# A change to a kernel

A Trainium2 kernel in Tile. Each change is traced through the code before it is run; then its result is given, and at the end why.

## The inputs

From the reference program:

~~~python
D_MODEL = 1024
BATCH = 1
SEQ = 512
DEPTH = 1
GRID_W = 64
CTX_LEN = 256
RET_W = D_MODEL // 2
RET_HEADS = 4
RET_HEAD_DIM = RET_W // RET_HEADS
RET_CHUNK = 128
ROPE_BASE = 10000.0
ROPE_FREQS = RET_HEAD_DIM // 4
FNET_W = D_MODEL // 4
FNET_GROUPS = 4
FNET_GROUP_DIM = FNET_W // FNET_GROUPS
GMLP_W = D_MODEL // 4
GMLP_GROUPS = 4
GMLP_GROUP_DIM = GMLP_W // GMLP_GROUPS
GMLP_CHUNK = 128
N_BRANCH = 3
D_FF = 4 * D_MODEL
EPS = 1e-6
IN_W = 4 * RET_W + FNET_W + 2 * GMLP_W + N_BRANCH * D_MODEL
IN_SPLITS = (RET_W, 2 * RET_W, 3 * RET_W, 4 * RET_W, 4 * RET_W + FNET_W,
             4 * RET_W + FNET_W + GMLP_W, 4 * RET_W + FNET_W + 2 * GMLP_W)
kernel_name = "hybrid_retention_fourier_sgu_prefix_dit"
_first_inputs = setup_inputs
_narrow_inputs = setup_inputs
~~~

The reference program's inputs, by name, type and shape:

~~~text
x: float32 [1, 512, 1024]
c: float32 [1, 1024]
ctx: float32 [1, 256, 1024]
c_ctx: float32 [1024]
w_mod: float32 [1, 1024, 6144]
b_mod: float32 [1, 6144]
g_pre_mix: float32 [1, 1024]
g_post_mix: float32 [1, 1024]
g_pre_mlp: float32 [1, 1024]
g_post_mlp: float32 [1, 1024]
w_in: float32 [1, 1024, 5888]
ret_decay_logit: float32 [1, 2, 4]
sgu_w_s: float32 [1, 4, 128, 128]
sgu_b_s: float32 [1, 4, 128]
sgu_norm: float32 [1, 256]
w_branch_a: float32 [1, 512, 1024]
w_branch_b: float32 [1, 256, 1024]
w_branch_c: float32 [1, 256, 1024]
w_out: float32 [1, 1024, 1024]
w_up: float32 [1, 1024, 4096]
w_down: float32 [1, 4096, 1024]
~~~

## The kernel

This version passes the check below.

~~~python
from contextlib import ExitStack
import numpy as np
import concourse.bass as bass
import concourse.tile as tile
from concourse import mybir
from concourse._compat import with_exitstack
F32 = mybir.dt.float32
F32R = mybir.dt.float32r
BF16 = mybir.dt.bfloat16
F16 = mybir.dt.float16
AF = mybir.ActivationFunctionType
ALU = mybir.AluOpType
AX = mybir.AxisListType
P = 128
D = 1024
KT = D // P
L = 512
LC = 256
H = 4
HD = 128
EPS = 1e-6
@with_exitstack
def kernel_body(ctx: ExitStack, tc: tile.TileContext, i: dict, out: bass.AP):
    nc = tc.nc
    V, S, PE, G = nc.vector, nc.scalar, nc.tensor, nc.gpsimd
    const = ctx.enter_context(tc.tile_pool(name="const", bufs=1))
    slot_pool = ctx.enter_context(tc.tile_pool(name="slots", bufs=28))
    aux_pool = ctx.enter_context(tc.tile_pool(name="aux", bufs=9))
    raw_pool = ctx.enter_context(tc.tile_pool(name="raw", bufs=3))
    hi_pool = ctx.enter_context(tc.tile_pool(name="whi", bufs=3))
    lo_pool = ctx.enter_context(tc.tile_pool(name="wlo", bufs=3))
    work = ctx.enter_context(tc.tile_pool(name="work", bufs=5))
    small = ctx.enter_context(tc.tile_pool(name="small", bufs=1))
    psum = ctx.enter_context(tc.tile_pool(name="psum", bufs=8, space=bass.MemoryType.PSUM))
    def slot(shape, dt, name):
        return slot_pool.tile(shape, dt, name=name, tag="s")
    def aux(shape, dt, name):
        return aux_pool.tile(shape, dt, name=name, tag="a")
    def bank(name="ps"):
        return psum.tile([P, 512], F32, name=name, tag="ps")
    def tmp(name, n=512):
        return work.tile([P, n], F32, name=name, tag="t")
    def f32(ap):
        return ap.bitcast(F32)
    ctx.enter_context(tc.manual_schedule(engines={mybir.EngineType.PE, mybir.EngineType.SP}))
    plan = ([("kq", k) for k in range(KT)] + [("u", 0), ("u", 1), ("vs", 0), ("vs", 1), ("f", 0), ("f", 1)]
            + [("gate", 0)] + [("v", a) for a in range(4)] + [("gate", 1)] + [("dft_l", a) for a in range(4)] + [("gate", 2)]
            + [("v", a) for a in range(4, 8)] + [("k", a) for a in range(4)])
    for h in range(H):
        plan += [("g", h), ("gate", 3 + 2 * h), ("gate", 4 + 2 * h)]
    for n in range(11, 24):
        plan += [("gate", n)] + ([("out", n - 16)] if 16 <= n < 20 else [])
    plan += [("abc", m) for m in range(KT)] + [("out", m) for m in range(4, KT)]
    plan += [("upr", k) for k in range(KT)] + [("up", KT + m) for m in range(KT)]
    for q in range(1, 4):
        plan += [("down", KT * (q - 1) + m) for m in range(KT)]
        plan += [("up", KT * (q + 1) + m) for m in range(KT)] if q < 3 else []
    plan += [("down", 24 + m) for m in range(KT)]
    index = {key: n for n, key in enumerate(plan)}
    place = {("out", m): aux for m in range(4)}
    place[("out", 7)] = slot
    place.update({("upr", k): aux if 2 <= k <= 5 else slot for k in range(KT)})
    place.update({("down", 24 + m): slot for m in range(6)})
    source = {"kq": "w_kq", "u": "w_u", "vs": "w_vs", "f": "w_f", "gate": "w_gate", "v": "w_v", "dft_l": "dft_l",
              "k": "w_k", "g": "w_g", "out": "w_out", "abc": "w_abc", "upr": "w_up0", "up": "w_up", "down": "w_down"}
    ready = {}
    fetched = [0]
    latest = [None]
    def fetch(later=False):
        key = plan[fetched[0]]
        fetched[0] += 1
        where = place.get(key)
        size = 516 if key[0] == "dft_l" else 1024
        raw = raw_pool.tile([P, size], F32, name="raw", tag="raw")
        nc.sync.dma_start(out=raw, in_=i[source[key[0]]][{"v": key[1] % 4, "up": key[1] - KT}.get(key[0], key[1])])
        hi = where([P, 1024], F32R, "rhi") if where else hi_pool.tile([P, size], F32R, name="whi", tag="whi")
        with tc.high_priority(offset=30):
            S.activation(out=hi, in_=raw, func=AF.Copy)
        lo = where([P, 1024], F32R, "rlo") if where else lo_pool.tile([P, size], F32R, name="wlo", tag="wlo")
        ready[key] = (hi, lo)
        rest = lambda: V.tensor_tensor(out=lo, in0=raw, in1=f32(hi), op=ALU.subtract)
        if later:
            return rest
        with tc.high_priority(offset=30):
            return rest()
    def prefetch(kind, n):
        while fetched[0] <= index[kind, n]:
            fetch()
    def chunk(kind, n, ahead=2):
        key = (kind, n)
        while fetched[0] < min(len(plan), index[key] + 1 + ahead):
            fetch()
        return ready.pop(key)
    def split(dst_hi, dst_lo, src):
        S.activation(out=dst_hi, in_=src, func=AF.Copy)
        V.tensor_tensor(out=dst_lo, in0=src, in1=f32(dst_hi), op=ALU.subtract)
    def mm3(ps, w, x, first, last):
        PE.matmul(ps, w[0], x[0], start=first, stop=False)
        PE.matmul(ps, w[0], x[1], start=False, stop=False)
        latest[0] = PE.matmul(ps, w[1], x[0], start=False, stop=last)
    def hl(t, sl=slice(None)):
        return t[:, 0, sl], t[:, 1, sl]
    def product(ps, w, xs_, sl=slice(None)):
        for k in range(KT):
            ks = slice(128 * k, 128 * k + 128)
            mm3(ps, (w[0][:, ks], w[1][:, ks]), hl(xs_[k], sl), k == 0, k == KT - 1)
    xs, wmod1 = [], []
    def load_x(a):
        t = slot([P, 2, L], F32, "x")
        nc.sync.dma_start(out=t, in_=i["xT"][:, 2 * a:2 * a + 2, :])
        xs.append(t)
    def xk(k):
        return xs[k // 2][:, k % 2, :]
    def load_wmod1(k, j):
        if j == 1:
            wmod1.append({})
        wmod1[k][j] = slot([P, D], F32, "wmod1")
        nc.sync.dma_start(out=wmod1[k][j], in_=i["w_modT"][j, k])
    ones = const.tile([P, P], F32, name="ones")
    G.memset(ones, 1.0)
    eps_c = const.tile([P, 1], F32, name="eps_c")
    G.memset(eps_c, EPS)
    eps_h = const.tile([P, 1], F32, name="eps_h")
    G.memset(eps_h, -0.5 * EPS)
    probe = const.tile([P, 1], F32, name="probe")
    prologue = tc.manual_schedule(engines={mybir.EngineType.DVE, mybir.EngineType.Activation, mybir.EngineType.Pool})
    prologue.__enter__()
    c8 = aux([8, 2 * P + KT], F32, "c8")
    nc.scalar.dma_start(out=c8, in_=i["c"])
    c8, sel = c8[:, 0:2 * P].rearrange("a (j p) -> a j p", j=2), c8[:, 2 * P:]
    vecs = const.tile([P, 10, KT], F32, name="vecs")
    nc.gpsimd.dma_start(out=vecs, in_=i["vecs"])
    xl = small.tile([P, 8], F32, name="xl")
    nc.gpsimd.dma_start(out=xl, in_=i["logit"])
    G_PRE, G_POST, G_PRE2, G_POST2 = range(6, 10)
    for a in range(4):
        load_x(a)
    load_wmod1(0, 1)
    load_wmod1(0, 0)
    def keep_warm(n):
        ps = bank("warm")
        for _ in range(n):
            PE.matmul(ps, ones, ones.unsqueeze(1).broadcast_to([P, 4, P]), start=True, stop=True)
    s8 = aux([8, 2, P], F32, "s8")
    def silu8():
        S.activation(out=s8, in_=c8, func=AF.Sigmoid)
        V.tensor_tensor(out=s8, in0=s8, in1=c8, op=ALU.mult)
    def spread(j):
        pbs = [bank(), bank()]
        for k in range(KT):
            PE.matmul(pbs[k // 4][:, 128 * (k % 4):128 * (k % 4) + 128], sel[:, k:k + 1].broadcast_to([KT, P]), s8[:, j],
                      start=True, stop=True)
        return pbs
    def keep(dst, pbs, hhs=range(2)):
        for hh in hhs:
            S.copy(out=dst[:, 512 * hh:512 * hh + 512], in_=pbs[hh])
    def rstd(sums, n, size, r, between=None):
        step = size // len(sums)
        r0, w, a = tmp("r0", size), tmp("w", size), tmp("a", size)
        cuts = [slice(step * e, step * e + step) for e in range(len(sums))]
        for sl, ss in zip(cuts, sums):
            S.activation(out=r0[:, sl], in_=ss, func=AF.Abs_reciprocal_sqrt, scale=1.0 / n, bias=eps_c)
            if between:
                S.activation(out=w[:, sl], in_=ss, func=AF.Identity, scale=-0.5 / n, bias=eps_h)
            else:
                V.tensor_scalar(out=w[:, sl], in0=ss, scalar1=-0.5 / n, scalar2=-0.5 * EPS, op0=ALU.mult, op1=ALU.add)
        for sl in cuts:
            S.activation(out=a[:, sl], in_=r0[:, sl], func=AF.Square)
        if between:
            between()
        for sl in cuts:
            V.tensor_tensor(out=a[:, sl], in0=a[:, sl], in1=w[:, sl], op=ALU.mult)
        for sl in cuts:
            V.scalar_tensor_tensor(out=r[:, sl], in0=a[:, sl], scalar=1.5, in1=r0[:, sl], op0=ALU.add, op1=ALU.mult)
    cb = const.tile([P, D], F32, name="cb")
    mod = const.tile([P, 6, KT], F32, name="mod")
    modc = const.tile([P, 2, KT], F32, name="modc")
    gs1 = const.tile([P, KT], F32, name="gs1")
    gs1c = const.tile([P, KT], F32, name="gs1c")
    def matvec(wt, cvec, bias_col, dst_col, keep=False):
        prod = work.tile([P, D], BF16, name="prod", tag="t") if keep else wt
        return V.tensor_tensor_reduce(out=prod, in0=wt, in1=cvec, scale=1.0, scalar=bias_col,
                               op0=ALU.mult, op1=ALU.add, accum_out=dst_col)
    def scale_col(dst, sc, g):
        V.scalar_tensor_tensor(out=dst, in0=sc, scalar=1.0, in1=g, op0=ALU.add, op1=ALU.mult)
    def scaled(xr, x, gs, r):
        V.scalar_tensor_tensor(out=xr, in0=x, scalar=gs, in1=r, op0=ALU.mult, op1=ALU.mult)
    def shifted(hi, lo, xr, sh):
        S.activation(out=hi, in_=xr, func=AF.Identity, bias=sh)
        return lambda: V.scalar_tensor_tensor(out=lo, in0=xr, scalar=sh, in1=f32(hi), op0=ALU.add, op1=ALU.subtract)
    def matvec1(k, j):
        matvec(wmod1[k][j], cb, vecs[:, j, k:k + 1], mod[:, j, k:k + 1], keep=True)
        if j == 1:
            scale_col(gs1[:, k:k + 1], mod[:, 1, k:k + 1], vecs[:, G_PRE, k:k + 1])
    S.activation(out=probe, in_=eps_c, func=AF.Sigmoid)
    ssx = [bank("ssx")[:, 0:256] for _ in range(2)]
    def x_squares(a):
        sq = aux([P, 2, L], F32, "sq")
        if a < 3:
            S.activation(out=sq[:, 0], in_=xs[a][:, 0], func=AF.Square)
            V.tensor_tensor(out=sq[:, 1], in0=xs[a][:, 1], in1=xs[a][:, 1], op=ALU.mult)
        else:
            S.activation(out=sq, in_=xs[a], func=AF.Square)
        V.tensor_tensor(out=sq[:, 0], in0=sq[:, 0], in1=sq[:, 1], op=ALU.add)
        for e in range(2):
            PE.matmul(ssx[e], ones, sq[:, 0, 256 * e:256 * e + 256], start=a == 0, stop=a == 3)
    keep_warm(3)
    silu8()
    pbs = spread(0)
    x_squares(0)
    S.activation(out=probe, in_=eps_c, func=AF.Abs_reciprocal_sqrt)
    x_squares(1)
    x_squares(2)
    keep(cb, pbs)
    x_squares(3)
    matvec1(0, 1)
    rx = aux([P, L], F32, "rx")
    rstd(ssx, D, L, rx, lambda: matvec1(0, 0))
    ccb = aux([P, D], F32, "ccb")
    pbc = spread(1)
    keep_warm(3)
    hs = []
    def scale_x(k, parts=1):
        xr = tmp("xr")
        for e in range(parts):
            sl = slice(L // parts * e, L // parts * (e + 1))
            scaled(xr[:, sl], xk(k)[:, sl], gs1[:, k:k + 1], rx[:, sl])
        return xr
    def make_h(k, xr, parts=1):
        h = slot([P, 2, L], F32R, "h")
        hs.append(h)
        cuts = [slice(L // parts * e, L // parts * (e + 1)) for e in range(parts)]
        rests = [shifted(h[:, 0, sl], h[:, 1, sl], xr[:, sl], mod[:, 0, k:k + 1]) for sl in cuts]
        return lambda: [rest() for rest in rests]
    lg = const.tile([P, 8], F32, name="lg")
    lgn = const.tile([P, 8], F32, name="lgn")
    def log_sigmoid():
        ax, y, z, z2, pp = (small.tile([P, 8], F32, name=f"ls{n}", tag=f"v{n}") for n in range(5))
        G.tensor_scalar(out=ax, in0=xl, scalar1=-1.0, scalar2=None, op0=ALU.mult)
        V.tensor_tensor(out=ax, in0=ax, in1=xl, op=ALU.max)
        yield
        S.activation(out=y, in_=ax, func=AF.Exp, scale=-1.0)
        yield
        V.tensor_scalar(out=z, in0=y, scalar1=2.0, scalar2=None, op0=ALU.add)
        V.reciprocal(out=z, in_=z)
        G.tensor_tensor(out=z, in0=z, in1=y, op=ALU.mult)
        G.tensor_tensor(out=z2, in0=z, in1=z, op=ALU.mult)
        G.tensor_scalar(out=pp, in0=z2, scalar1=1.0 / 23.0, scalar2=None, op0=ALU.mult)
        for n in range(21, 1, -2):
            G.tensor_scalar(out=pp, in0=pp, scalar1=1.0 / n, scalar2=None, op0=ALU.add)
            G.tensor_tensor(out=pp, in0=pp, in1=z2, op=ALU.mult)
        G.tensor_scalar(out=pp, in0=pp, scalar1=1.0, scalar2=None, op0=ALU.add)
        G.tensor_tensor(out=pp, in0=pp, in1=z, op=ALU.mult)
        G.tensor_scalar(out=pp, in0=pp, scalar1=-2.0, scalar2=None, op0=ALU.mult)
        G.tensor_scalar(out=xl, in0=xl, scalar1=0.0, scalar2=None, op0=ALU.min)
        G.tensor_tensor(out=lg, in0=xl, in1=pp, op=ALU.add)
        G.tensor_scalar(out=lgn, in0=lg, scalar1=-1.0, scalar2=None, op0=ALU.mult)
        yield
    steps = log_sigmoid()
    kq = [bank(f"kq{n}") for n in range(8)]
    low = fetch(later=True)
    keep(ccb, pbc, [0])
    xr = scale_x(0, 2)
    rest = make_h(0, xr, 2)
    keep(ccb, pbc, [1])
    for k in range(KT):
        if k == 0:
            low()
        rest()
        if k + 1 < KT:
            load_wmod1(k + 1, 1)
            load_wmod1(k + 1, 0)
            low = fetch(later=True)
            matvec1(k + 1, 1)
        w = ready.pop(("kq", k))
        if k < 7:
            for sub in range(3):
                for n in range(8):
                    PE.matmul(kq[n], w[sub % 2][:, 128 * n:128 * n + 128], hs[k][:, sub // 2],
                              start=k == 0 and sub == 0, stop=False)
        else:
            for n in range(8):
                sl = slice(128 * n, 128 * n + 128)
                mm3(kq[n], (w[0][:, sl], w[1][:, sl]), hl(hs[k]), False, k == KT - 1)
        if k + 1 < KT:
            matvec1(k + 1, 0)
            xr = scale_x(k + 1)
            rest = make_h(k + 1, xr)
            low()
        if k in (1, 3, 4):
            next(steps)
    last_split = fetch()
    prologue.__exit__(None, None, None)
    tabk = aux([P, 2, L], F32, "tabk")
    tabq = aux([P, 2, L], F32, "tabq")
    nc.sync.dma_start(out=tabk, in_=i["rope"][:, 0])
    nc.sync.dma_start(out=tabq, in_=i["rope"][:, 1])
    bg = [(j, k) for j in (2, 4, 3, 5) for k in range(KT)]
    loaded = []
    def background(n=1):
        for _ in range(n):
            if bg:
                j, k = bg.pop(0)
                t = raw_pool.tile([P, D], F32, name="wmod2", tag="wmod2", bufs=2)
                load = nc.gpsimd.dma_start(out=t, in_=i["w_modT"][j, k])
                tc.add_manual_dep(load.ins, latest[0].ins.name,
                                  mybir.DependencyInfo(mybir.DependencyClass.Sync, mybir.DependencyReason.DATA))
                loaded.append((t, j, k))
            if len(loaded) > 1 or (loaded and not bg):
                t, j, k = loaded.pop(0)
                matvec(t, cb, vecs[:, j, k:k + 1], mod[:, j, k:k + 1])
    kq_rot = [None] * H
    def rope(n):
        if n < H:
            kq_rot[n] = slot([P, 2, L], F32, "kq")
        table, dst, ps = (tabk, tabq)[n // H], kq_rot[n % H][:, n // H], kq[n]
        b = tmp("rb")
        with tc.high_priority(offset=60):
            V.tensor_tensor(out=dst, in0=ps, in1=table[:, 0], op=ALU.mult)
        S.copy(out=b[0:64], in_=ps[64:128])
        S.copy(out=b[64:128], in_=ps[0:64])
        V.tensor_tensor(out=b, in0=b, in1=table[:, 1], op=ALU.mult)
        V.tensor_tensor(out=dst, in0=dst, in1=b, op=ALU.add)
    hcs, xcs = [], []
    def context_matvec(k):
        with tc.issue_after(last_split.ins):
            for j in range(2):
                matvec(wmod1[k][j], ccb, vecs[:, j, k:k + 1], modc[:, j, k:k + 1])
        scale_col(gs1c[:, k:k + 1], modc[:, 1, k:k + 1], vecs[:, G_PRE, k:k + 1])
    def context_load():
        for a in range(2):
            t = aux([P, 4, LC], F32, "xc")
            nc.sync.dma_start(out=t, in_=i["ctxT"][:, 4 * a:4 * a + 4, :])
            xcs.append(t)
        acc = tmp("sqc_sum").rearrange("p (a c) -> p a c", a=2)
        for a in range(2):
            sq = aux([P, 4, LC], F32, "sqc")
            S.activation(out=sq, in_=xcs[a], func=AF.Square)
            V.tensor_tensor(out=sq[:, 0:2], in0=sq[:, 0:2], in1=sq[:, 2:4], op=ALU.add)
            V.tensor_tensor(out=acc[:, a], in0=sq[:, 0], in1=sq[:, 1], op=ALU.add)
        return acc
    rc = aux([P, LC], F32, "rc")
    def context_rstd(acc):
        ssc = bank()
        for a in range(2):
            PE.matmul(ssc[:, 0:LC], ones, acc[:, a], start=a == 0, stop=a == 1)
        rstd([ssc[:, 0:LC]], D, LC, rc)
    def context_h(k):
        xr = tmp("xrc", LC)
        scaled(xr, xcs[k // 4][:, k % 4], gs1c[:, k:k + 1], rc)
        if k % 2 == 0:
            t = slot([P, 2, 2, LC], F32R, "hc")
            hcs.extend([t[:, 0], t[:, 1]])
        shifted(hcs[k][:, 0], hcs[k][:, 1], xr, modc[:, 0, k:k + 1])()
    ug = slot([P, 2, L], F32, "ug")
    def u_proj(j):
        ps = bank()
        product(ps, chunk("u", j), hs)
        S.activation(out=ug[:, j], in_=ps, func=AF.Gelu_apprx_tanh)
    vg = slot([P, 4, 256], F32, "vg")
    pvs = []
    def vs_proj(a):
        if a == 0:
            pvs.extend([bank(), bank()])
        w = chunk("vs", a)
        for kk in range(4):
            k = 4 * a + kk
            sl = slice(256 * kk, 256 * kk + 256)
            for t in range(4):
                ps = pvs[t // 2][:, 256 * (t % 2):256 * (t % 2) + 256]
                tk = slice(128 * t, 128 * t + 128)
                first = k == 0 and t % 2 == 0
                last = k == KT - 1
                PE.matmul(ps, hs[k][:, 0, tk], w[0][:, sl], start=first, stop=False, skip_group_check=True)
                PE.matmul(ps, hs[k][:, 0, tk], w[1][:, sl], start=False, stop=False, skip_group_check=True)
                PE.matmul(ps, hs[k][:, 1, tk], w[0][:, sl], start=False, stop=last, skip_group_check=True)
        if a == 1:
            for t in range(2):
                S.activation(out=vg[:, 2 * t:2 * t + 2, :], in_=pvs[t].rearrange("p (a c) -> p a c", a=2),
                             func=AF.Gelu_apprx_tanh)
    fT = []
    def f_proj(j):
        ps = bank()
        product(ps, chunk("f", j), hs)
        t = slot([P, 2, L], F32R, "fT")
        split(t[:, 0], t[:, 1], ps)
        fT.append(t)
    gsil = {}
    def g_proj(h):
        ps = bank()
        product(ps, chunk("g", h), hs)
        if h % 2 == 0:
            gsil[h // 2] = slot([P, 2, L], F32, "gsil")
        dst = gsil[h // 2][:, h % 2]
        S.activation(out=dst, in_=ps, func=AF.Sigmoid)
        V.tensor_tensor(out=dst, in0=dst, in1=ps, op=ALU.mult)
    gates = {}
    def gate(n):
        ps = bank()
        product(ps, chunk("gate", n), hs)
        if n % 2 == 0:
            gates[n] = slot([P, 2, L], F32, "gate")
        S.activation(out=gates[n - n % 2][:, n % 2], in_=ps, func=AF.Sigmoid)
    sguT = []
    gn = const.tile([P, 2], F32, name="gn")
    bsb = aux([P, 2, P], F32, "bsb")
    def sgu_prepare():
        nc.sync.dma_start(out=gn, in_=i["g_norm"])
        nc.sync.dma_start(out=bsb, in_=i["b_s"])
        wst = tmp("wst")
        nc.sync.dma_start(out=wst, in_=i["w_sT"])
        wsh = aux([P, 2, 4 * P], F32R, "wsh")
        split(wsh[:, 0], wsh[:, 1], wst)
        sq = aux([P, 16, 64], F32, "sqv")
        vg3 = vg.rearrange("p a (g c) -> p (a g) c", g=4)
        S.activation(out=sq, in_=vg3, func=AF.Square)
        ss, w, r0, a = (small.tile([P, 16], F32, name=f"sv{n}", tag=f"v{n}") for n in range(4))
        V.tensor_reduce(out=ss, in_=sq, axis=AX.X, op=ALU.add)
        V.tensor_scalar(out=w, in0=ss, scalar1=-0.5 / 64, scalar2=-0.5 * EPS, op0=ALU.mult, op1=ALU.add)
        S.activation(out=r0, in_=ss, func=AF.Abs_reciprocal_sqrt, scale=1.0 / 64, bias=eps_c)
        V.tensor_tensor(out=a, in0=r0, in1=r0, op=ALU.mult)
        V.tensor_tensor(out=a, in0=a, in1=w, op=ALU.mult)
        V.scalar_tensor_tensor(out=r0, in0=a, scalar=1.5, in1=r0, op0=ALU.add, op1=ALU.mult)
        V.tensor_tensor(out=vg3, in0=vg3, in1=r0.unsqueeze(2).broadcast_to([P, 16, 64]), op=ALU.mult)
        vn = aux([P, 4, 256], F32R, "vnh"), aux([P, 4, 256], F32R, "vnl")
        split(vn[0], vn[1], vg)
        return wsh, vn
    def sgu(wsh, vn):
        for j in range(2):
            t = slot([P, 2, L], F32R, "sguT")
            s = tmp("sg")
            for c in range(2):
                ps = bank()
                for d in range(2):
                    n = 2 * c + d
                    mm3(ps[:, 256 * d:256 * d + 256], [v[:, n, 128 * j:128 * j + 128] for v in vn],
                        hl(wsh, slice(256 * j, 256 * j + 256)), True, True)
                pv = ps.rearrange("p (d g t) -> p d g t", d=2, g=2)
                for g in range(2):
                    rowsl = slice(64 * g, 64 * g + 64)
                    V.scalar_tensor_tensor(
                        out=s[rowsl, 256 * c:256 * c + 256].rearrange("p (d t) -> p d t", d=2),
                        in0=pv[rowsl, :, g], scalar=gn[rowsl, j:j + 1],
                        in1=bsb[rowsl, j].unsqueeze(1).broadcast_to([64, 2, P]),
                        op0=ALU.mult, op1=ALU.add)
            V.tensor_tensor(out=s, in0=s, in1=ug[:, j], op=ALU.mult)
            split(t[:, 0], t[:, 1], s)
            sguT.append(t)
    fourT = []
    dch = aux([P, 2, 512], F32R, "dch")
    def fourier_load():
        dc = tmp("dc")
        nc.sync.dma_start(out=dc, in_=i["dft_c"])
        split(dch[:, 0], dch[:, 1], dc)
    def fourier_channels():
        ptk = []
        for n in range(2):
            ps = bank()
            t = aux([P, 2, 512], F32R, "ptk")
            for e in range(2):
                a = 2 * n + e
                for j in range(2):
                    mm3(ps[:, 256 * e:256 * e + 256], hl(fT[j], slice(128 * a, 128 * a + 128)),
                        hl(dch, slice(256 * j, 256 * j + 256)), j == 0, j == 1)
                ptk.append((t[:, 0, 256 * e:256 * e + 256], t[:, 1, 256 * e:256 * e + 256]))
            split(t[:, 0], t[:, 1], ps)
        return ptk
    def fourier_tokens(ptk):
        pa, pb, p32 = bank()[:, 0:258], bank()[:, 0:258], bank()[0:4, 0:258]
        for a in range(4):
            w = chunk("dft_l", a)
            for ps, cols, wsl in ((pa, slice(0, 128), slice(0, 258)), (pb, slice(128, 256), slice(258, 516)),
                                  (p32, slice(128, 132), slice(0, 258))):
                mm3(ps, [t[:, cols] for t in ptk[a]], [t[:, wsl] for t in w], a == 0, a == 3)
        b = tmp("fb", 258)
        S.copy(out=b, in_=pb)
        V.memset(b[0:4], 0.0)
        back = slice(255, 0, -1)
        for j, (one, other) in enumerate(((ALU.subtract, ALU.add), (ALU.add, ALU.subtract))):
            y = tmp("fy")
            V.tensor_tensor(out=y[:, 0:257], in0=pa[:, 0:257], in1=b[:, 0:257], op=one)
            V.tensor_tensor(out=y[:, 257:512], in0=pa[:, back], in1=b[:, back], op=other)
            if j == 1:
                V.tensor_copy(out=y[0:4, 0:257], in_=p32[:, 0:257])
                V.tensor_copy(out=y[0:4, 257:512], in_=p32[:, back])
            t = slot([P, 2, L], F32R, "fourT")
            split(t[:, 0], t[:, 1], y)
            fourT.append(t)
    v_tok = [slot([P, 2, 512], F32, "v") for _ in range(2)]
    def token_rows(kind, first, hh, pss, a):
        w = chunk(kind, first + a)
        for kk in range(2):
            k = 2 * a + kk
            sl = slice(512 * kk, 512 * kk + 512)
            for t, ps in enumerate(pss):
                mm3(ps, hl(hh[k], slice(128 * t, 128 * t + 128)), (w[0][:, sl], w[1][:, sl]), k == 0, k == KT - 1)
    posd = small.tile([P, 2, 2, 1], F32, name="posd")
    def context_weights():
        nc.sync.dma_start(out=posd.rearrange("p a b c -> p (a b c)"), in_=i["pos_state"])
        ws = small.tile([P, 2, 2, 4], F32, name="wstate")
        V.tensor_tensor(out=ws, in0=posd.broadcast_to([P, 2, 2, 4]),
                        in1=lg.rearrange("p (d h) -> p d h", d=2).unsqueeze(1).broadcast_to([P, 2, 2, 4]), op=ALU.mult)
        S.activation(out=ws, in_=ws, func=AF.Exp)
        V.tensor_scalar(out=ws, in0=ws, scalar1=float(HD) ** -0.5, scalar2=None, op0=ALU.mult)
        return ws
    def context_states(ws, pk, pc):
        vct = aux([P, 2, 512], F32, "vc")
        for t in range(2):
            S.copy(out=vct[:, t], in_=pc[t])
        kws = [aux([P, 2, 512], F32, "kw") for _ in range(2)]
        for d in range(2):
            for t in range(2):
                V.tensor_tensor(out=kws[d][:, t].rearrange("p (h e) -> p h e", h=4),
                                in0=pk[t].rearrange("p (h e) -> p h e", h=4),
                                in1=ws[:, t, d].unsqueeze(2).broadcast_to([P, 4, P]), op=ALU.mult)
        return kws, vct
    def context_products(kws, vct):
        st = [slot([P, 2, 512], F32R, "state") for _ in range(2)]
        for d in range(2):
            ps = bank()
            for h in range(4):
                hsl = slice(128 * h, 128 * h + 128)
                for t in range(2):
                    PE.matmul(ps[:, hsl], kws[d][:, t, hsl], vct[:, t, hsl], start=t == 0, stop=t == 1)
            split(st[d][:, 0], st[d][:, 1], ps)
        return st
    retT = []
    pos = slot([P, 896 + 2 * L], F16, "pos")
    dpos, qpos = pos[:, 0:896], pos[:, 896:].rearrange("p (d c) -> p d c", d=2)
    def ret_prepare(h):
        e = aux([P, 896], F32, "strip")
        V.tensor_scalar(out=e, in0=dpos, scalar1=lgn[:, 4 + h:5 + h], scalar2=None, op0=ALU.mult)
        V.scalar_tensor_tensor(out=e, in0=dpos, scalar=lg[:, h:h + 1], in1=e, op0=ALU.mult, op1=ALU.min)
        S.activation(out=e, in_=e, func=AF.Exp)
        parts = []
        for j in range(2):
            t = aux([P, 2, L], F32R, f"kqs{j}")
            split(t[:, 0], t[:, 1], kq_rot[h][:, j])
            parts.append(t)
        return e, parts[0], parts[1]
    def ret_prepare_out(h):
        hsl = slice(128 * h, 128 * h + 128)
        qdec = []
        for d in range(2):
            t = aux([P, 2, 512], F32R, "qdec")
            qd = tmp("qd")
            S.activation(out=qd, in_=qpos[:, d], func=AF.Exp, scale=lg[:, 4 * d + h:4 * d + h + 1])
            V.tensor_tensor(out=qd, in0=kq_rot[h][:, 1], in1=qd, op=ALU.mult)
            split(t[:, 0], t[:, 1], qd)
            qdec.append(t)
        vh = aux([P, 2, 4, P], F32R, "vh")
        for t in range(2):
            split(vh[:, 0, 2 * t:2 * t + 2], vh[:, 1, 2 * t:2 * t + 2], v_tok[t][:, :, hsl])
        return qdec, vh
    def ret_scores(h, strip, kT, qT):
        pT = []
        for s in range(4):
            ps = bank()
            mm3(ps, hl(kT, slice(128 * s, 128 * s + 128)), hl(qT), True, True)
            t = aux([P, 2, 512], F32R, "pT")
            d = tmp("pd")
            V.tensor_tensor(out=d, in0=ps, in1=strip[:, 384 - 128 * s:896 - 128 * s], op=ALU.mult)
            split(t[:, 0], t[:, 1], d)
            pT.append(t)
        return pT
    def ret_out(h, qdec, vh, pT):
        po = bank()
        hsl = slice(128 * h, 128 * h + 128)
        for d in range(2):
            mm3(po, hl(state[d], hsl), hl(qdec[d]), d == 0, False)
        for s in range(4):
            mm3(po, (vh[:, 0, s], vh[:, 1, s]), hl(pT[s]), False, s == 3)
        sq = tmp("osq")
        S.activation(out=sq, in_=po, func=AF.Square)
        return po, sq
    def ret_norm(h, po, sq):
        ss = bank()
        PE.matmul(ss, ones, sq, start=True, stop=True)
        r = tmp("ro")
        rstd([ss], HD, L, r)
        V.tensor_tensor(out=r, in0=r, in1=po, op=ALU.mult)
        V.tensor_tensor(out=r, in0=r, in1=gsil[h // 2][:, h % 2], op=ALU.mult)
        t = slot([P, 2, L], F32R, "retT")
        split(t[:, 0], t[:, 1], r)
        retT.append(t)
    rope(0)
    rope(1)
    rope(2)
    rope(3)
    u_proj(0)
    context_matvec(0)
    u_proj(1)
    context_matvec(1)
    vs_proj(0)
    rope(4)
    acc = context_load()
    vs_proj(1)
    rope(5)
    context_matvec(2)
    f_proj(0)
    context_rstd(acc)
    fourier_load()
    rope(6)
    context_matvec(3)
    f_proj(1)
    rope(7)
    context_matvec(4)
    gate(0)
    context_matvec(5)
    context_matvec(6)
    context_matvec(7)
    for k in range(4):
        context_h(k)
    px = [bank() for _ in range(4)]
    for a in range(4):
        token_rows("v", 0, hs, px, a)
        if a == 1:
            wsh, vn = sgu_prepare()
    for t in range(4):
        S.copy(out=v_tok[t // 2][:, t % 2], in_=px[t])
    ptk = fourier_channels()
    nc.sync.dma_start(out=pos, in_=i["pos"])
    for k in range(4, 8):
        context_h(k)
    gate(1)
    sgu(wsh, vn)
    fourier_tokens(ptk)
    ws = context_weights()
    gate(2)
    pc = [bank() for _ in range(2)]
    pk = [bank() for _ in range(2)]
    for a in range(4):
        token_rows("v", 4, hcs, pc, a)
    dec = ret_prepare(0)
    for a in range(4):
        token_rows("k", 0, hcs, pk, a)
    kws, vct = context_states(ws, pk, pc)
    prev = None
    for h in range(H):
        pts = ret_scores(h, *dec)
        if h == 0:
            g_proj(0)
            state = context_products(kws, vct)
            gate(3)
            ops = ret_prepare_out(0)
        else:
            g_proj(h)
            ret_norm(h - 1, *prev)
            gate(3 + 2 * h)
        background()
        prev = ret_out(h, *ops, pts)
        if h + 1 < H:
            dec = ret_prepare(h + 1)
        gate(4 + 2 * h)
        background()
        if h + 1 < H:
            ops = ret_prepare_out(h + 1)
    gate(11)
    ret_norm(3, *prev)
    background()
    for n in range(12, 24):
        gate(n)
        background(2 if n < 16 else 1)
    while len(bg) > 7 or len(loaded) > 1:
        background()
    gg1 = const.tile([P, KT], F32, name="gg1")
    gs2 = const.tile([P, KT], F32, name="gs2")
    gg2 = const.tile([P, KT], F32, name="gg2")
    V.tensor_tensor(out=gg1, in0=mod[:, 2], in1=vecs[:, G_POST], op=ALU.mult)
    scale_col(gs2, mod[:, 4], vecs[:, G_PRE2])
    branch_in = retT + fourT + sguT
    merged = []
    for m in range(KT):
        w = chunk("abc", m)
        pss = [bank() for _ in range(3)]
        for k in (4, 5, 6, 7, 0, 1, 2, 3):
            b = 0 if k < 4 else (1 if k < 6 else 2)
            sl = slice(128 * k, 128 * k + 128)
            mm3(pss[b], (w[0][:, sl], w[1][:, sl]), hl(branch_in[k]), k in (0, 4, 6), k in (3, 5, 7))
        acc = []
        for b in (1, 2, 0):
            n = 8 * b + m
            t = tmp(f"mg{b}")
            V.tensor_tensor(out=t, in0=pss[b], in1=gates[n - n % 2][:, n % 2], op=ALU.mult)
            acc.append(t)
        V.tensor_tensor(out=acc[0], in0=acc[0], in1=acc[1], op=ALU.add)
        V.tensor_tensor(out=acc[0], in0=acc[0], in1=acc[2], op=ALU.add)
        t = slot([P, 2, L], F32R, "merged")
        split(t[:, 0], t[:, 1], acc[0])
        merged.append(t)
    HT = L // 2
    halves = [slice(0, HT), slice(HT, L)]
    def add_squares(acc, src, first):
        if first:
            S.activation(out=acc, in_=src, func=AF.Square)
        else:
            q = work.tile([P, 2, HT], F32, name="sqh", tag="t")
            with tc.high_priority(offset=150):
                S.activation(out=q, in_=src, func=AF.Square)
                V.tensor_tensor(out=acc, in0=acc, in1=q, op=ALU.add)
    def total(acc):
        ps = bank()
        for e in range(2):
            PE.matmul(ps[:, 0:HT], ones, acc[:, e], start=e == 0, stop=e == 1)
        return ps[:, 0:HT]
    def over(r, n):
        return r.unsqueeze(1).broadcast_to([P, n, HT])
    xs.clear()
    for a in range(4):
        load_x(a)
    wo = {}
    ys = {}
    sums = [aux([P, 2, 2, HT], F32, "sums") for _ in range(2)]
    h2 = [slot([P, 2, L], F32R, "h2") for _ in range(KT)]
    def out_proj(half, m):
        if half == 0:
            wo[m] = chunk("out", m)
        if m % 4 == 0:
            ys[half, m // 4] = slot([P, 4, HT], F32, "y")
        ps = bank()
        product(ps[:, 0:HT], wo[m], merged, halves[half])
        y = ys[half, m // 4]
        S.activation(out=y[:, m % 4], in_=ps[:, 0:HT], func=AF.Copy)
        if m % 2 == 1:
            add_squares(sums[half][:, 0], y[:, m % 4 - 1:m % 4 + 1], m == 1)
            for n in (m - 1, m):
                S.activation(out=y[:, n % 4], in_=y[:, n % 4], func=AF.Copy, scale=gg1[:, n:n + 1])
    def mix_residual(half):
        r = tmp("ry", HT)
        rstd([total(sums[half][:, 0])], D, HT, r)
        for a in range(4):
            y = ys[half, a // 2]
            x = xs[a][:, :, halves[half]]
            if a % 2 == 0:
                V.tensor_tensor(out=y, in0=y, in1=over(r, 4), op=ALU.mult)
            V.tensor_tensor(out=x, in0=x, in1=y[:, 2 * (a % 2):2 * (a % 2) + 2], op=ALU.add)
            add_squares(sums[half][:, 1], x, a == 0)
    def mlp_input(half):
        r = tmp("rx2", HT)
        rstd([total(sums[half][:, 1])], D, HT, r)
        for m in range(KT):
            xr = tmp("xr2", HT)
            scaled(xr, xk(m)[:, halves[half]], gs2[:, m:m + 1], r)
            shifted(h2[m][:, 0, halves[half]], h2[m][:, 1, halves[half]], xr, mod[:, 3, m:m + 1])()
    hidden = {}
    def activate(n, sl, ps):
        r = tmp("relu", sl.stop - sl.start)
        S.activation(out=r, in_=ps, func=AF.Relu)
        S.activation(out=r, in_=r, func=AF.Square)
        split(hidden[n][:, 0, sl], hidden[n][:, 1, sl], r)
    def up(q, m):
        n = KT * q + m
        w = chunk("up", n)
        hidden[n] = (aux if q % 2 else slot)([P, 2, L], F32R, "a2")
        ps = bank()
        product(ps, w, h2)
        activate(n, slice(0, L), ps)
    wu = []
    pus = {}
    def up_first(half, k):
        if half == 0:
            wu.append(chunk("upr", k, 3))
        if k == 0:
            pus[half] = [bank("pu") for _ in range(4)]
        w = wu[k]
        x = hl(h2[k], halves[half])
        for m in range(KT):
            ps = pus[half][m // 2][:, HT * (m % 2):HT * (m % 2) + HT]
            ms = slice(128 * m, 128 * m + 128)
            for n, (a, b) in enumerate(((0, 0), (0, 1), (1, 0))):
                latest[0] = PE.matmul(ps, w[a][:, ms], x[b], start=k == 0 and n == 0 and m % 2 == 0,
                                      stop=k == KT - 1 and n == 2, skip_group_check=True)
    def up_first_done(half):
        for m in range(KT):
            if half == 0:
                hidden[m] = slot([P, 2, L], F32R, "a2")
            activate(m, halves[half], pus[half][m // 2][:, HT * (m % 2):HT * (m % 2) + HT])
    for m in range(KT):
        out_proj(0, m)
    out_proj(1, 0)
    mix_residual(0)
    for m in range(1, 6):
        out_proj(1, m)
        prefetch("upr", min(m, 4))
    mlp_input(0)
    for m in range(6, 8):
        out_proj(1, m)
    up_first(0, 0)
    up_first(0, 1)
    mix_residual(1)
    for k in range(2, 7):
        up_first(0, k)
    mlp_input(1)
    up_first(0, 7)
    up_first_done(0)
    for k in range(KT):
        up_first(1, k)
    up_first_done(1)
    y2 = [slot([P, 2, L], F32, "y2") for _ in range(4)]
    def yk(m):
        return y2[m // 2][:, m % 2]
    def down(q, m):
        ps = bank()
        product(ps, chunk("down", KT * q + m), [hidden[KT * q + k] for k in range(KT)])
        if q == 0:
            S.copy(out=yk(m), in_=ps)
        else:
            V.tensor_tensor(out=yk(m), in0=yk(m), in1=ps, op=ALU.add)
    for m in range(KT):
        up(1, m)
        background()
    V.tensor_tensor(out=gg2, in0=mod[:, 5], in1=vecs[:, G_POST2], op=ALU.mult)
    for q in range(1, 4):
        for m in range(KT):
            down(q - 1, m)
        if q < 3:
            for m in range(KT):
                up(q + 1, m)
    wd = {}
    last_squares = []
    sums2 = aux([P, 2, 2, HT], F32, "sums2")
    def last_down(half, m):
        if half == 0:
            wd[m] = chunk("down", 24 + m)
        ps = bank()
        product(ps[:, 0:HT], wd[m], [hidden[24 + k] for k in range(KT)], halves[half])
        y = yk(m)[:, halves[half]]
        V.tensor_tensor(out=y, in0=y, in1=ps[:, 0:HT], op=ALU.add)
        if half == 1 and m >= 6:
            q = tmp("sql", HT)
            S.activation(out=q, in_=y, func=AF.Square)
            last_squares.append(q)
            S.activation(out=y, in_=y, func=AF.Copy, scale=gg2[:, m:m + 1])
        elif m % 2 == 1:
            y = y2[m // 2]
            add_squares(sums2[:, half], y[:, :, halves[half]], m == 1)
            for e in range(2):
                S.activation(out=y[:, e, halves[half]], in_=y[:, e, halves[half]], func=AF.Copy,
                             scale=gg2[:, m - 1 + e:m + e])
    def finish(half, ss):
        r = tmp("ry2", HT)
        rstd([ss], D, HT, r)
        for a in range(4):
            y, x = y2[a][:, :, halves[half]], xs[a][:, :, halves[half]]
            V.tensor_tensor(out=y, in0=y, in1=over(r, 2), op=ALU.mult)
            (G if half == 1 and a % 2 == 0 else V).tensor_tensor(out=x, in0=x, in1=y, op=ALU.add)
            nc.sync.dma_start(out=out[:, 2 * a:2 * a + 2, halves[half]], in_=x)
    for m in range(KT):
        last_down(0, m)
    last_down(1, 0)
    finish(0, total(sums2[:, 0]))
    for m in range(1, 7):
        last_down(1, m)
    ss = bank()[:, 0:HT]
    V.tensor_tensor(out=sums2[:, 1, 0], in0=sums2[:, 1, 0], in1=sums2[:, 1, 1], op=ALU.add)
    V.tensor_tensor(out=sums2[:, 1, 0], in0=sums2[:, 1, 0], in1=last_squares[0], op=ALU.add)
    last_down(1, 7)
    PE.matmul(ss, ones, sums2[:, 1, 0], start=True, stop=False)
    PE.matmul(ss, ones, last_squares[1], start=False, stop=True)
    finish(1, ss)
def _tiles(w):
    kt, m = w.shape[0] // P, w.shape[1] // P
    return np.ascontiguousarray(w.reshape(kt, P, m, P).transpose(2, 1, 0, 3)).reshape(m, P, kt * P)
def _rows(w, per):
    kt, m = w.shape[0] // P, w.shape[1]
    return np.ascontiguousarray(w.reshape(kt // per, per, P, m).transpose(0, 2, 1, 3)).reshape(kt // per, P, per * m)
def _constants():
    f8 = np.float64
    t = np.arange(L)
    freqs = (10000.0 ** (-np.arange(32, dtype=f8) / 32)).astype(np.float32)
    ang = np.concatenate([(t // 64).astype(np.float32)[None] * freqs[:, None],
                          (t % 64).astype(np.float32)[None] * freqs[:, None]], axis=0).astype(f8)
    cos, sin = np.cos(ang), np.sin(ang)
    base = np.stack([np.concatenate([cos, cos]), np.concatenate([-sin, sin])], axis=1)
    rope = np.stack([base * HD ** -0.5, base], axis=1).astype(np.float32)
    b = 2 * np.pi * (np.outer(np.arange(64), np.arange(33)) % 64) / 64
    dft_c = np.zeros((2, P, 2, P))
    for g in range(4):
        row, col = slice(64 * (g % 2), 64 * (g % 2) + 64), slice(4 + 31 * g, 35 + 31 * g)
        dft_c[g // 2, row, 0, g], dft_c[g // 2, row, 1, g] = np.cos(b[:, 0]), np.cos(b[:, 32])
        dft_c[g // 2, row, 0, col], dft_c[g // 2, row, 1, col] = np.cos(b[:, 1:32]), np.sin(b[:, 1:32])
    dft_c = dft_c.transpose(1, 0, 2, 3).reshape(P, 512)
    al = 2 * np.pi * (np.outer(t, np.arange(258)) % L) / L
    sc = 1.0 / np.sqrt(L * 64.0)
    dft_l = np.concatenate([np.cos(al) * sc, np.sin(al) * sc], axis=1).reshape(4, P, 516)
    p = np.arange(P)[:, None]
    pos = np.concatenate([np.arange(896)[None] - 384 - p, np.broadcast_to(np.concatenate([t + 1, L - t]), (P, 2 * L))], axis=1)
    s = p + 128 * np.arange(2)[None]
    pos_state = np.stack([LC - 1 - s, s], axis=2).reshape(P, 4)
    out = dict(rope=rope, dft_c=dft_c, dft_l=dft_l, pos_state=pos_state)
    out = {k: np.ascontiguousarray(v, dtype=np.float32) for k, v in out.items()}
    out["pos"] = pos.astype(np.float16)
    return out
def _fourier_rows(w):
    g, c = np.arange(4)[:, None], np.arange(1, 32)[None]
    return w[np.concatenate([64 * np.arange(4), (64 * g + c).ravel(), 64 * np.arange(4) + 32, (64 * g + 64 - c).ravel()])]
def _layout(a):
    def cols(v):
        return v.reshape(-1, KT, P).transpose(2, 0, 1)
    w_in = a["w_in"][0]
    cuts = np.cumsum([0, 512, 512, 512, 512, 256, 256, 256, 3072])
    q, k, v, g, f, u, vs, gt = (w_in[:, cuts[n]:cuts[n + 1]] for n in range(8))
    arr = {
        "c": np.concatenate([a["c"].reshape(8, P), a["c_ctx"].reshape(8, P), np.eye(8, dtype=np.float32)], axis=1),
        "logit": np.broadcast_to(a["ret_decay_logit"].reshape(1, 8), (P, 8)),
        "xT": a["x"][0].T.reshape(KT, P, L).transpose(1, 0, 2),
        "ctxT": a["ctx"][0].T.reshape(KT, P, LC).transpose(1, 0, 2),
        "vecs": np.concatenate([cols(a["b_mod"][0])] + [cols(a[n][0]) for n in
                               ("g_pre_mix", "g_post_mix", "g_pre_mlp", "g_post_mlp")], axis=1),
        "g_norm": a["sgu_norm"][0].reshape(2, P).T,
        "w_modT": a["w_mod"][0].T.reshape(6, KT, P, D),
        "w_kq": _rows(np.concatenate([k, q], axis=1), 1),
        "w_v": _rows(v, 2),
        "w_k": _rows(k, 2),
        "w_vs": _rows(vs, 4),
        "w_g": _tiles(g), "w_f": _tiles(f), "w_u": _tiles(u), "w_gate": _tiles(gt),
        "w_sT": a["sgu_w_s"][0].transpose(2, 0, 1).reshape(P, 4 * P),
        "b_s": np.repeat(a["sgu_b_s"][0].reshape(2, 2, P).transpose(1, 0, 2), 64, axis=0),
        "w_abc": _tiles(np.concatenate([a["w_branch_a"][0], _fourier_rows(a["w_branch_b"][0]), a["w_branch_c"][0]], axis=0)),
        "w_out": _tiles(a["w_out"][0]),
        "w_up0": _rows(a["w_up"][0][:, :D], 1),
        "w_up": _tiles(a["w_up"][0][:, D:]),
        "w_down": np.concatenate([_tiles(a["w_down"][0][D * n:D * n + D]) for n in range(4)]),
    }
    arr.update(_constants())
    return {n: np.ascontiguousarray(v) for n, v in arr.items()}
def kernel(**inputs):
    import concourse.bacc as _bacc
    from concourse.bass_utils import run_bass_kernel_spmd as _run
    arr = _layout({n: np.asarray(v) for n, v in inputs.items()})
    nc = _bacc.Bacc("TRN2", target_bir_lowering=False, num_devices=1)
    aps = {n: nc.dram_tensor(f"in_{n}", v.shape, mybir.dt.from_np(v.dtype), kind="ExternalInput").ap()
           for n, v in arr.items()}
    out = nc.dram_tensor("out_y", (P, KT, L), F32, kind="ExternalOutput").ap()
    with tile.TileContext(nc) as tc:
        kernel_body(tc, aps, out)
    r = _run(nc, [{f"in_{n}": v for n, v in arr.items()}], core_ids=[0])
    y = r.results[0]["out_y"]
    return np.ascontiguousarray(y.transpose(2, 1, 0).reshape(1, L, D))
~~~

## The check

Each version is built for the chip and then run in the instruction-level simulator with its race detector on. The run must end, and the outputs must be finite and agree with the reference within bounds. A version can fail by a data race, a semaphore race, a deadlock, NaN or inf, wrong values, a read of memory that it has not written, or a refusal by the build. The simulator fills memory that was never written with NaN and refuses most reads of bytes that still belong to an earlier tile. Tile gives a tile its slot at its first write; tiles of one tag take their slots in the order in which the code first writes them, while other ready work may be reordered; a deadlock over slots is found when the kernel is built.

## Change 1, to the kernel above

~~~diff
--- before.py
+++ after.py
@@ -116,8 +116,9 @@
             wmod1.append({})
         wmod1[k][j] = slot([P, D], F32, "wmod1")
         nc.sync.dma_start(out=wmod1[k][j], in_=i["w_modT"][j, k])
-    ones = const.tile([P, P], F32, name="ones")
-    G.memset(ones, 1.0)
+    ones_r = const.tile([P, P], F32R, name="ones")
+    G.memset(ones_r, 1.0)
+    ones = f32(ones_r)
     eps_c = const.tile([P, 1], F32, name="eps_c")
     G.memset(eps_c, EPS)
     eps_h = const.tile([P, 1], F32, name="eps_h")
@@ -572,10 +573,13 @@
             mm3(po, (vh[:, 0, s], vh[:, 1, s]), hl(pT[s]), False, s == 3)
         sq = tmp("osq")
         S.activation(out=sq, in_=po, func=AF.Square)
-        return po, sq
+        parts = [work.tile([P, L], F32R, name="osqr", tag="t") for _ in range(2)]
+        split(parts[0], parts[1], sq)
+        return po, parts
     def ret_norm(h, po, sq):
         ss = bank()
-        PE.matmul(ss, ones, sq, start=True, stop=True)
+        for n in range(2):
+            PE.matmul(ss, ones_r, sq[n], start=n == 0, stop=n == 1)
         r = tmp("ro")
         rstd([ss], HD, L, r)
         V.tensor_tensor(out=r, in0=r, in1=po, op=ALU.mult)
~~~

### Trace

1. The hunks in order.
 - Hunk 1: the `const` tile "ones" becomes `ones_r`, F32R [128,128], written by `G.memset(ones_r, 1.0)`; `ones` becomes an F32 bitcast view of it.
 - Hunk 2a: `ret_out` allocates two F32R [128,512] tiles in `work`, tag "t" (`bufs=5`), fills them with `split`, and returns `po, parts`.
 - Hunk 2b: `ret_norm` runs two matmuls with `ones_r` into one bank in place of one fp32 matmul.

2. Do all users of `ones` still get defined bytes? The memset writes all 128x128 elements before any reader in code order. `keep_warm`, `x_squares`, `context_rstd`, `total` and the last `ss` use the view. `f32(ap)` is `ap.bitcast(F32)`, already applied to whole F32R tiles in `f32(hi)`, and `ones.unsqueeze(1)` in `keep_warm` needs only an access pattern. The view aliases the same tile, so Tile tracks the memset as its producer. The number 1.0 is the same bit pattern in either dtype and loses nothing on rounding. These matmuls remain F32 by F32.

3. Is `G.memset` legal with an F32R output? GPSIMD may write SBUF, and the destination is a 4-byte SBUF tile, so memory and alignment are fine. The kernel's other F32R tiles are written by `S.activation` and `V.tensor_tensor`; no printed memset writes F32R. The Trainium skill does not say whether a memset may name float32r. This stays open as a possible refusal by the build; the printed lines neither prove nor exclude it.

4. Are the new operands legal and correctly named? `split(parts[0], parts[1], sq)` makes ScalarE write hi, then VectorE write `sq - f32(hi)`. Both inputs lie in SBUF from partition 0, hence the same start quadrant. All three tiles are [128,512], 2048 bytes per partition, equal to the "t" maximum already set by `tmp` and by `prod` (1024 bf16). The pool does not grow. `prev = ret_out(...)` now holds `(po, parts)`, and `ret_norm(h - 1, *prev)` indexes `sq[0]` and `sq[1]`: both are written.

5. Can five "t" slots jam? Hand run for h=0: `ret_out(0)` writes sq, p0, p1, so three are live. The last reader of sq is the subtraction in `split`, so then p0 and p1 hold two. `ret_prepare(1)` takes aux tiles only; `gate(4)` takes none; `background()` uses "wmod2" and its matvec writes `wt`. `ret_prepare_out(1)` takes qd twice, one after the other, each released by its own split. `ret_scores(1)` takes d four times, each needing only its score bank, the strip and a pT slot. That leaves three slots circulating beside p0 and p1.

6. At `ret_norm(0)` the PE reads p0 and p1 before `rstd` writes r0, w, a and finally r. The matmuls need `ss` and the parts, not a further "t" slot. After them no parts are live, and four tiles (r0, w, a, r) fit in five. Were p0 and p1 still draining when r0 takes a slot, r0, w and a would fill the remaining three, and r waits only for matmuls that do not depend on it.

7. Middle trip h=2: `ret_norm(1)` precedes `ret_out(2)` in code, so the parts of two heads need not coexist; the next sq waits at most for older tiles whose readers come earlier. Last trip h=3: only `gate(11)` lies before `ret_norm(3, *prev)`. No tile here waits for a reader that in turn needs that tile.

8. Do the banks change? `po` lives from `ret_out` to the `V.tensor_tensor` with `in1=po`, as before. `sq` is still the early reader of `po`. `ss` remains one bank, 512 columns. The first matmul has start=True and clears the written bits, the second start=False, stop=True and adds; no other group shares that bank. Tile orders VectorE and ScalarE reads after the second.

9. Are the values right? F32R hi plus its residual carries sq to roughly the accuracy of the existing hi/lo products, and ones is exact, so both terms of the product are kept: no ones residual is needed. `rstd([ss], HD, L, r)` sees the same sum over 128 partitions.

10. Ordering of the added instructions: ScalarE's Square feeds its own Copy, and VectorE reads both; Tile supplies these semaphores. PE stays in written order under `manual_schedule`, with the two matmuls adjacent.

11. Weighing: slots, banks, values and ordering close. The riskiest new access is p0 and p1 held across `ret_scores`, closed by the matmuls that read them before `rstd`. The only unclosed point is the F32R memset of step 3, which would be met first, at the build. A pass is the more likely forecast, with a refusal by the build as the alternative.

Verdict before the run: it passes the check (chance of passing: 60 in 100).

### Result

The version was refused by the build.

~~~text
AssertionError: memset: ap has dtype dt.float32r, which MEMSET cannot write (the compiler back end fails NEFF generation with NCC_IXCG864, an ISA check); memset a float32 bitcast of the access pattern instead, ap.bitcast(dt.float32), which fills it with the constant's float32 bits (a float32r matmul truncates the low 12 mantissa bits of whatever the tile holds)
  line 940, in kernel: kernel_body(tc, aps, out)
  line 120, in kernel_body: G.memset(ones_r, 1.0)
~~~

## Trying a fix

Step 3 left this fault open: line 120, `G.memset(ones_r, 1.0)`, gives MEMSET the dtype float32r, which it cannot write, and line 940 is only the call. The repair writes through the float32 view `ones`, as the message advises; the other printed memsets name F32 tiles.

~~~diff
--- before.py
+++ after.py
@@ -118,6 +118,6 @@
         nc.sync.dma_start(out=wmod1[k][j], in_=i["w_modT"][j, k])
     ones_r = const.tile([P, P], F32R, name="ones")
-    G.memset(ones_r, 1.0)
     ones = f32(ones_r)
+    G.memset(ones, 1.0)
     eps_c = const.tile([P, 1], F32, name="eps_c")
     G.memset(eps_c, EPS)
~~~

The memset now names float32 and fills the same bytes; 1.0 has zero low mantissa bits, so truncation to float32r loses nothing. No tile is added. The two parts held across `ret_scores` leave three of five "t" slots, enough for `qd` and `d` to circulate. The remaining risk is a second refusal, if the build wants the stationary float32r operand written by an instruction with a float32r output. Chance of passing: 81 in 100.

The patched version passed the check.

The pass confirms that filling the float32 view is accepted and that the float32r matmuls of `ret_norm` then give values within bounds; the patched version was not run on a chip. The second refusal that the forecast feared did not come. The patch cures the fault and keeps every other line of the change. The five "t" slots sufficed in this run, though no run tested the new `split` alone.

## Why change 1 failed

The deciding rule comes from the message: the output dtype of a memset must be one that MEMSET can write, even where the bytes to be stored are the same. Before the change the operand was an `F32` tile, which protected the line. A float32 view of the F32R tile restores that, and `ones_r` still reaches `PE.matmul` as float32r.

On a chip. The build refuses this version, so no program exists and nothing reaches a chip.

The trace in hindsight. Step 3 met the right line and asked the right question, then left it open; step 11 nevertheless ranked a pass above it. Memory and alignment were settled by "GPSIMD may write SBUF, and the destination is a 4-byte SBUF tile", but the dtype itself was the issue.

The printed code gave a warning. The other memsets write F32: `eps_c`, `eps_h`, and `V.memset(b[0:4], 0.0)`. The other F32R tiles are filled by `S.activation`, `V.tensor_tensor` or, in `shifted`, `V.scalar_tensor_tensor`, which the list in step 3 left out. Step 3 noted that no printed memset writes F32R but drew too little weight from it.

The two parts are 2048 bytes per partition each, as step 4 has it, and the "t" hand run of steps 5 to 7 found no jam, in accordance with the patched version's pass. Step 2's claim that 1.0 loses nothing in float32r agrees with the message's truncation rule. Step 7 miscounted the last trip with "only `gate(11)` lies before": `gate(10)` and a `background()` call also lie between `ret_out(3)` and `ret_norm(3, *prev)`. Neither writes a "t" tile, so its conclusion holds.

To carry over. When a change retypes a tile to F32R, check that each instruction which fills it may write that dtype; a memset may not, but it can fill a float32 bitcast of the tile.
